# A change to a kernel

A Trainium2 kernel in Tile for eight cores. Each change is traced through the code before it is run; then its result is given, and at the end why.

## The inputs

From the reference program:

~~~python
D_MODEL = 1024
BATCH = 1
SEQ = 1024
DEPTH = 1
HEAD_DIM = 64
N_SB_HEADS = 6
DIL_GROUPS = ((128, 1), (512, 4), (2048, 16))
HG = 2
N_DIL_HEADS = HG * len(DIL_GROUPS)
N_X_HEADS = 4
N_MEM = 256
D_FF = 2816
N_BUCKETS = 32
MAX_DISTANCE = 2048
Q_BLOCK = 128
EPS = 1e-6
N_BRANCH = 3
SB_W = N_SB_HEADS * HEAD_DIM
DIL_W = N_DIL_HEADS * HEAD_DIM
DIL_OUT_W = HG * HEAD_DIM
X_W = N_X_HEADS * HEAD_DIM
IN_COLS = 3 * SB_W + 3 * DIL_W + X_W + N_BRANCH * D_MODEL
kernel_name = "hybrid_gated_stickbreak_dilated_memory_macaron"
_drawn_inputs = setup_float32
def setup_float32(seed: int = 0) -> dict:
    key = jax.random.key(0)
    ks = jax.random.split(key, 24)
    f32 = jnp.float32
    def w(k, shape, fan_in, mult=1.0):
        return jax.random.normal(k, shape, f32) * (mult * fan_in ** -0.5)
    def gain(k, shape):
        return 1.0 + 0.05 * jax.random.normal(k, shape, f32)
    return {
        "x": jax.random.normal(ks[0], (BATCH, SEQ, D_MODEL), f32),
        "mem": jax.random.normal(ks[1], (BATCH, N_MEM, D_MODEL), f32),
        "rel_bias": 0.2 * jax.random.normal(ks[2], (N_BUCKETS, N_DIL_HEADS), f32),
        "ffn1_norm": gain(ks[3], (DEPTH, D_MODEL)),
        "ffn1_w_gu": w(ks[4], (DEPTH, D_MODEL, 2 * D_FF), D_MODEL),
        "ffn1_w_down": w(ks[5], (DEPTH, D_FF, D_MODEL), D_FF),
        "mix_norm": gain(ks[6], (DEPTH, D_MODEL)),
        "mem_norm": gain(ks[7], (DEPTH, D_MODEL)),
        "w_in": w(ks[8], (DEPTH, D_MODEL, IN_COLS), D_MODEL),
        "w_mem_kv": w(ks[9], (DEPTH, D_MODEL, 2 * X_W), D_MODEL),
        "dil_q_gain": gain(ks[10], (DEPTH, HEAD_DIM)),
        "dil_k_gain": gain(ks[11], (DEPTH, HEAD_DIM)),
        "x_q_gain": gain(ks[12], (DEPTH, HEAD_DIM)),
        "x_k_gain": gain(ks[13], (DEPTH, HEAD_DIM)),
        "w_br_sb": w(ks[14], (DEPTH, SB_W, D_MODEL), SB_W),
        "w_br_dil": w(ks[15], (DEPTH, DIL_OUT_W, D_MODEL), DIL_OUT_W),
        "w_br_x": w(ks[16], (DEPTH, X_W, D_MODEL), X_W),
        "w_out": w(ks[17], (DEPTH, D_MODEL, D_MODEL), D_MODEL),
        "ffn2_norm": gain(ks[18], (DEPTH, D_MODEL)),
        "ffn2_w_gu": w(ks[19], (DEPTH, D_MODEL, 2 * D_FF), D_MODEL),
        "ffn2_w_down": w(ks[20], (DEPTH, D_FF, D_MODEL), D_FF),
    }
def setup_float32(seed=0):
    import zlib
    import numpy as np
    out = dict(_drawn_inputs(seed))
    spreads = {}
    factors = {'rel_bias': 26.037,
     'ffn1_norm': 2.728,
     'mem_norm': 8.0,
     'dil_q_gain': 8.0,
     'dil_k_gain': 8.0,
     'x_q_gain': 8.0,
     'x_k_gain': 8.0,
     'ffn2_norm': 3.089}
    for name, (base, spread) in spreads.items():
        noise = np.random.default_rng([zlib.crc32(name.encode()), seed]).standard_normal(out[name].shape)
        drawn = base * np.exp(spread * noise) if base else spread * noise
        out[name] = jnp.asarray(drawn.astype(out[name].dtype))
    for name, factor in factors.items():
        out[name] = (out[name] * factor).astype(out[name].dtype)
    return out
def setup_inputs():
    return {k: jnp.asarray(v).astype(jnp.bfloat16) for k, v in setup_float32(0).items()}
~~~

## The kernel

This version passes the check below. Parts that the changes do not touch are left out, as marked.

~~~python
import math
from contextlib import ExitStack
import ml_dtypes
import numpy as np
import concourse.bass as bass
import concourse.tile as tile
from concourse import mybir
F32 = mybir.dt.float32
F16 = mybir.dt.float16
BF16 = mybir.dt.bfloat16
ALU = mybir.AluOpType
ACT = mybir.ActivationFunctionType
AX = mybir.AxisListType
GROUPS = [list(range(8))]
EPS = 1e-6
NEG = -29952.0
HID = 1.0 / 32.0
SB_PAIRS = ((7, 0), (6, 1), (5, 2), (4, 3))
LINE16, LINE4, LINE1 = 255, 255, 79
N_LINES = LINE16 + 2 * LINE4 + 8 * LINE1
# ... lines 21 to 44 left out
def _consts():
    p = np.arange(128)
    eye = np.eye(128)
    f16 = np.concatenate([eye, eye[::-1], eye * 2 * HID], 1).astype(np.float16)
# ... lines 49 to 60 left out
def kernel(tc, ins, outs):
    with tc.manual_schedule(engines={mybir.EngineType.PE}):
        _body(tc, ins, outs)
def _body(tc, ins, outs):
    nc = tc.nc
    out = outs[0]
    x = ins["x"]
# ... lines 68 to 70 left out
    dmk = nc.inline_tensor(cmask, name="c_mask")
    doh = nc.inline_tensor(coh, name="c_oh")
    pid = nc.partition_id()
    sp, act, dve, pool, pe = nc.sync, nc.scalar, nc.vector, nc.gpsimd, nc.tensor
    SYNC = mybir.DependencyInfo(mybir.DependencyClass.Sync, mybir.DependencyReason.DATA)
    with ExitStack() as st:
        wp = st.enter_context(tc.sbuf_pool(name="wp", bufs=12))
        cp = st.enter_context(tc.sbuf_pool(name="cp", bufs=1))
        sm = st.enter_context(tc.sbuf_pool(name="sm", bufs=4))
        dr = st.enter_context(tc.tile_pool(name="dr", bufs=1, space=bass.MemoryType.DRAM))
        m2 = st.enter_context(tc.psum_pool(name="m2", bufs=2))
        tp = st.enter_context(tc.psum_pool(name="tp", bufs=2))
        ac = st.enter_context(tc.psum_pool(name="ac", bufs=1))
        def m2t(name):
# ... lines 85 to 92 stand in the diff
        nhalf = cp.tile([128, 16], F32, name="nhalf")
        dve.memset(nhalf[:], -0.5)
        def power(ms, cols, name):
            rr = sm.tile([128, cols], F32, name=name + "_rr", tag="rr%d" % cols, bufs=6)
            pool.tensor_tensor(rr[:], ms, nhalf[:, 0:cols], ALU.pow)
            return rr
        f1 = ExitStack()
        fp = f1.enter_context(tc.sbuf_pool(name="fp", bufs=1))
        fx = f1.enter_context(tc.sbuf_pool(name="fx", bufs=2))
        def x_tile(name, src):
            t = fx.tile([128, 1024], BF16, name=name, tag="xt", bufs=7)
            sp.dma_start(out=t[:], in_=src)
            return t
        def load_x(c):
# ... lines 107 to 109 left out
        cb = cp.tile([128, 624], BF16, name="cb")
        wsel, tri, nones, idb = cb[:, 0:240], cb[:, 240:368], cb[:, 368:496], cb[:, 496:624]
        idf = cp.tile([128, 384], F16, name="idf")
        ident, flip, ident16 = idf[:, 0:128], idf[:, 128:256], idf[:, 256:384]
        xts = {0: load_x(0)}
        act.dma_start(out=cb[:], in_=dbf[:, :])
        g1 = cp.tile([128, 8], BF16, name="g1")
        act.dma_start(out=g1[:], in_=ins["ffn1_norm"].rearrange("o (k p) -> p (o k)", p=128))
        wgu = ins["ffn1_w_gu"].rearrange("o (k p) c -> p (o k) c", p=128)
        wst = []
        for kh in range(2):
            t = wslot("wst")
            v = t[:, 0:2816].rearrange("p (k a c) -> p k a c", k=4, a=2)
            for ab in range(2):
                sp.dma_start(out=v[:, :, ab, :], in_=wgu[:, 4 * kh:4 * kh + 4, bass.ds(pid * 352 + 2816 * ab, 352)])
            wst.append(v)
            xts[kh + 1] = load_x(kh + 1)
        act.dma_start(out=idf[:], in_=d16[:, :])
        wd = fp.tile([128, 3, 1024], BF16, name="wd")
        wdd = ins["ffn1_w_down"]
# ... lines 130 to 133 left out
        g1f = cp.tile([128, 8], F32, name="g1f")
        dve.tensor_copy(g1f[:], g1[:])
        wab = fp.tile([128, 8, 2, 352], F16, name="wab")
        x_own = cp.tile([128, 1024], BF16, name="x_own")
        sp.dma_start(out=x_own[:], in_=x.rearrange("o (i r) d -> i (o r) d", r=8)[:, bass.ds(pid, 1), :].rearrange("i r d -> i (r d)"))
        bt = f1.enter_context(tc.sbuf_pool(name="bt", bufs=1))
# ... lines 140 to 143 left out
        sp.dma_start(out=rb[0:32, :], in_=ins["rel_bias"][:, :])
        gm = cp.tile([128, 8], BF16, name="gm")
        sp.dma_start(out=gm[:], in_=ins["mem_norm"].rearrange("o (k p) -> p (o k)", p=128))
        gx = cp.tile([128, 8], BF16, name="gx")
        sp.dma_start(out=gx[:], in_=ins["mix_norm"].rearrange("o (k p) -> p (o k)", p=128))
        g2 = cp.tile([128, 8], BF16, name="g2")
        sp.dma_start(out=g2[:], in_=ins["ffn2_norm"].rearrange("o (k p) -> p (o k)", p=128))
        hg = cp.tile([128, 4], BF16, name="hg")
        for j, n in enumerate(("dil_q_gain", "dil_k_gain", "x_q_gain", "x_k_gain")):
            for half in range(2):
                sp.dma_start(out=hg[64 * half:64 * half + 64, j:j + 1], in_=ins[n].rearrange("o d -> d o"))
        gk = cp.tile([128, 2], F32, name="gk")
        for j in range(2):
            dve.scalar_tensor_tensor(gk[:, j:j + 1], hg[:, 2 * j:2 * j + 1], 0.125, hg[:, 2 * j + 1:2 * j + 2], ALU.mult, ALU.mult)
        msk = cp.tile([128, 1, 16], BF16, name="msk")
        sp.dma_start(out=msk[:], in_=dmk[bass.ds(pid, 1), :, :].rearrange("o p j -> p o j"))
        win = ins["w_in"].rearrange("o (k p) c -> p (o k) c", p=128)
        def load_cols(src, segs, name, after=None):
# ... lines 162 to 164 left out
            for c0, w in segs:
                d = sp.dma_start(out=v[:, :, o:o + w], in_=src[:, :, c0:c0 + w])
                if after is not None:
                    tc.add_manual_dep(d.ins, after.ins.name, SYNC, reason="bulk loads paced behind the exchanges")
# ... lines 169 to 172 left out
        mems = [x_tile("mm%d" % mt, ins["mem"][0, mt * 128:(mt + 1) * 128, :]) for mt in range(2)]
        W = {}
        SEGS = {"A": [(384, 384), (1536, 128)], "B": [(1664, 256), (768, 256)], "C": [(1024, 128), (1920, 384)],
                "D": [(0, 384), (1152, 128)], "E": [(1280, 256), (2304, 256)]}
        for b in range(6):
            SEGS["G%d" % b] = [(2560 + 512 * b, 512)]
        def load_w(names, after):
            for n in names:
                if n == "mem":
                    W[n] = load_cols(ins["w_mem_kv"].rearrange("o (k p) c -> p (o k) c", p=128), [(0, 512)], "wkv", after)
                else:
                    W[n] = load_cols(win, SEGS[n], "w" + n, after)
                after = None
        dl = dr.tile([6, N_LINES], BF16, name="dl")
        bm = cp.tile([128, 2, 768], BF16, name="bm")
# ... lines 188 to 191 left out
        def bias_lines(j):
            n0, n1 = 512 * j, min(512 * j + 512, N_LINES)
            pl = tpt("pl", F32)
            pe.matmul(pl[0:6, 0:n1 - n0], rb[:], oh[:, n0:n1], start=True, stop=True)
            dve.tensor_copy(lines[:, n0:n1], pl[0:6, 0:n1 - n0])
# ... lines 197 to 208 left out
        mkT = cp.tile([128, 2, 256], F16, name="mkT")
        mv = cp.tile([128, 2, 256], F16, name="mv")
        mT = []
        mk_tiles = []
        def head_rr(src, H, name):
            sq = sm.tile([128, H, 64], F32, name=name + "_sq", tag="hn_sq", bufs=1, padded_shape=[128, 10, 64])
            act.activation(sq[:].rearrange("p h d -> p (h d)"), src, ACT.Square)
            ss = sm.tile([128, H], F32, name=name + "_hs", tag="hn_ss", bufs=3, padded_shape=[128, 10])
            dve.tensor_reduce(ss[:], sq[:], AX.X, ALU.add)
            dve.tensor_scalar(ss[:], ss[:], 1.0 / 64, EPS, ALU.mult, ALU.add)
            rr = power(ss[:], H, name)
            return rr[:].unsqueeze(2).broadcast_to([128, H, 64])
        def heads(ap):
            return ap.rearrange("p (h d) -> p h d", d=64)
        def mem_T(mt):
            junk = fx.tile([128, 1024], BF16, name="junk", tag="junk", bufs=1)
            ss = sm.tile([128, 1], F32, name="mss", tag="ss1")
            act.activation(junk[:], mems[mt][:], ACT.Square, scale=1.0 / 32, accum_out=ss[:])
            ms = sm.tile([128, 1], F32, name="mms", tag="ms1")
            dve.tensor_scalar(ms[:], ss[:], EPS, None, ALU.add)
            rm = power(ms[:], 1, "mem")
            mn = bt.tile([128, 1024], F16, name="mn", tag="mn", bufs=1)
            dve.tensor_scalar(mn[:], mems[mt][:], rm[:, 0:1], None, ALU.mult)
            pt = tpt("mpt")
            for k in range(8):
                pe.transpose(pt[:, k * 128:(k + 1) * 128], mn[:, k * 128:(k + 1) * 128], ident)
            t = bt.tile([128, 8, 128], F16, name="mT%d" % mt)
            dve.tensor_tensor(t[:], pt[:].rearrange("p (k t) -> p k t", k=8),
                              gm[:].unsqueeze(2).broadcast_to([128, 8, 128]), ALU.mult)
# ... lines 238 to 249 stand in the diff
            for mt in range(2):
                for j in range(2):
                    pe.transpose(pm[:, 256 * j + 128 * mt:256 * j + 128 * mt + 128], mk_tiles[mt][:, 128 * j:128 * j + 128], ident)
# ... lines 253 to 259 stand in the diff
            pt = tpt("pt", BF16)
            for k in range(8):
                pe.transpose(pt[:, k * 128:(k + 1) * 128], xt[:, k * 128:(k + 1) * 128], idb)
            t = fx.tile([128, 8, 128], BF16, name="xT", tag="xT", bufs=3)
            dve.tensor_copy(t[:].rearrange("p k t -> p (k t)"), pt[:])
            xT[c] = t
            junk = fx.tile([128, 1024], BF16, name="junk", tag="junk", bufs=1)
            ss = sm.tile([128, 1], F32, name="ss", tag="ss1")
            act.activation(junk[:], xt[:], ACT.Square, scale=1.0 / 32, accum_out=ss[:])
            ms = sm.tile([128, 2], F32, name="ms", tag="ms2")
            dve.tensor_scalar(ms[:, 0:1], ss[:], EPS, None, ALU.add)
            dve.tensor_scalar(ms[:, 1:2], ss[:], HID ** -2, EPS * HID ** -2, ALU.mult, ALU.add)
            rrs[c] = power(ms[:], 2, "f1")
        def f1_ab(c):
            ab = m2t("ab")
# ... lines 275 to 277 left out
            sl = fx.tile([128, 352], F32, name="sl", tag="sl", bufs=2)
            mark = act.activation(sl[:], ab[:, 0, 0:352], ACT.Silu, scale=rrs[c][:, 0:1])
            if PACE[c]:
                load_w(PACE[c], mark)
            if c == 6:
                bias_tables()
            h = fx.tile([128, 352], F16, name="h", tag="h", bufs=2)
            dve.scalar_tensor_tensor(h[:], ab[:, 1, 0:352], rrs[c][:, 1:2], sl[:], ALU.mult, ALU.mult)
            return h
        def f1_hT(c, h):
            ph = tpt("ph")
            for k in range(3):
                w = 128 if k < 2 else 96
                pe.transpose(ph[0:w, k * 128:(k + 1) * 128], h[:, k * 128:k * 128 + w], ident)
            hT = fx.tile([128, 3, 128], F16, name="hT", tag="hT", bufs=2)
            act.activation(hT[:, 0:2, :], ph[:, 0:256].rearrange("p (k t) -> p k t", k=2), ACT.Copy)
# ... lines 294 to 300 stand in the diff
                    pe.matmul(dn[:, j, :], hTs[c][0:w, k, :], wd[0:w, k, 512 * j:512 * j + 512], start=(k == 0), stop=(k == 2))
            snd = fx.tile([128, 2, 512], F16, name="snd", tag="snd", bufs=3)
            if c % 2:
                act.activation(flat(snd), flat(dn), ACT.Copy)
            else:
                dve.tensor_copy(flat(snd), flat(dn))
            cc.remote_dma_broadcast_einops(recv[c][:], flat(snd), remote_sem=cc.sems[c], rearrange="R (i S) f -> S (R i) f")
# ... lines 308 to 314 stand in the diff
            f1_T(0)
            f1_T(1)
            for k in range(8):
                dve.tensor_scalar(wab[:, k, :, :], wst[k // 4][:, k % 4, :, :], g1f[:, k:k + 1], None, ALU.mult)
            for c in range(8):
# ... lines 320 to 326 stand in the diff
                    f1_red(c - 4, cc)
                if c + 2 < 8:
                    f1_T(c + 2)
                if c in (3, 4, 5):
                    bias_lines(c - 3)
                if c in (6, 7):
                    mem_T(c - 6)
                f1_hT(c, h)
# ... lines 335 to 358 stand in the diff
                for k in range(4):
                    pe.transpose(pt[:, k * 128:(k + 1) * 128], hn[j][:, k * 128:(k + 1) * 128], ident)
                ev = dve.tensor_tensor(hT[:, 4 * j:4 * j + 4, :], pt[:, 0:512].rearrange("p (k t) -> p k t", k=4),
                                  gain[:, 4 * j:4 * j + 4].unsqueeze(2).broadcast_to([128, 4, 128]), ALU.mult)
# ... lines 363 to 375 stand in the diff
        sendV = at.tile([128, 512], BF16, name="sendV")
        sendV4 = at.tile([128, 128], BF16, name="sendV4")
        own16 = at.tile([128, 128], F16, name="own16")
        v16 = at.tile([128, 128], BF16, name="v16")
        allKs = at.tile([128, 8, 384], F16, name="allKs")
        allKd = at.tile([128, 8, 272], F16, name="allKd")
        allV = at.tile([128, 8, 512], BF16, name="allV")
        allV4 = at.tile([128, 8, 128], BF16, name="allV4")
        qT = at.tile([128, 8, 2, 128], F16, name="qT")
        kbs = at.tile([128, 384], F16, name="kbs")
        kbd = at.tile([128, 384], F16, name="kbd")
        qb = at.tile([128, 1024], F16, name="qb")
        gt = [at.tile([128, 1024], F16, name="gt%d" % b) for b in range(3)]
        pool.memset(allKd[:, :, 0:16], 0.0)
        pool.memset(qT[0:64, :, 1, :], 0.0)
        pool.memset(qT[64:128, :, 0, :], 0.0)
        with tc.collective(replica_groups=GROUPS, shared_outs=[allKs[:], allV[:], allKd[:], allV4[:]], sems=4) as cc:
            psK = m2t("psK")
# ... lines 394 to 407 stand in the diff
            cc.remote_dma_broadcast_einops(allV[:], sendV[:], remote_sem=cc.sems[1], repeat="R (b i) f -> S (R i) b f", sizes={"i": 16})
            dve.tensor_tensor(heads(kbd[:]), heads(kf[:, 384:768]), rr, ALU.mult)
            act.activation(sendV4[:], psV[:, 0, 256:384], ACT.Copy)
            psQ = m2t("psQ")
            proj(psQ, 0, W["D"])
            pt = tpt("ptkd")
            for j in range(3):
                pe.transpose(pt[:, 128 * j:128 * j + 128], kbd[:, 128 * j:128 * j + 128], ident)
            dve.tensor_scalar(sendKd[:], pt[:, 0:256], gk[:, 0:1], None, ALU.mult)
            cc.remote_dma_broadcast_einops(allKd[:, :, 16:272], sendKd[:], remote_sem=cc.sems[2], repeat="R p f -> S p R f")
            cc.remote_dma_broadcast_einops(allV4[:], sendV4[:], remote_sem=cc.sems[3], repeat="R p f -> S p R f")
            sent = cc.last_trigger
            for s, t in ((0, allKs), (1, allV), (2, allKd), (3, allV4)):
                cc.wait_inc(cc.sems[s], 16, acquire=[t[:]])
        act.activation(v16[:], psV[:, 0, 384:512], ACT.Copy)
        dve.tensor_scalar(own16[:], pt[:, 256:384], gk[:, 0:1], None, ALU.mult)
        def later(dst, src):
            d = sp.dma_start(out=dst, in_=src)
            tc.add_manual_dep(d.ins, sent.ins.name, SYNC, reason="bulk loads behind the exchange")
        load_w(("G4", "G5"), sent)
        wbr = wslot("wbr")[:].rearrange("p (k c) -> p k c", c=1024)
        later(wbr[:, 0:3, :], ins["w_br_sb"].rearrange("o (k p) c -> p (o k) c", p=128))
        later(wbr[:, 3:4, :], ins["w_br_dil"].rearrange("o (k p) c -> p (o k) c", p=128))
        wbx = wslot("wbx")[:, 0:2048].rearrange("p (k c) -> p k c", c=1024)
        later(wbx, ins["w_br_x"].rearrange("o (k p) c -> p (o k) c", p=128))
        wout = []
        for j in range(2):
            v = wslot("wout")[:].rearrange("p (k c) -> p k c", c=1024)
            later(v, ins["w_out"][0, 512 * j:512 * j + 512, :].rearrange("(k p) c -> p k c", p=128))
            wout.append(v)
        w2 = ins["ffn2_w_gu"].rearrange("o (k p) c -> p (o k) c", p=128)
        w2d = ins["ffn2_w_down"].rearrange("o (k p) c -> p (o k) c", p=128)
        wgu2, wdn2 = [], []
        def load_f2(lo, hi):
            for n in range(lo, hi):
                if n < 11:
                    v = wslot("w2gu")[:].rearrange("p (k a c) -> p k a c", k=8, a=2)
                    for a in range(2):
                        later(v[:, :, a, :], w2[:, :, 2816 * a + 256 * n:2816 * a + 256 * n + 256])
                    wgu2.append(v)
                else:
                    m = n - 11
                    nk = min(4, 22 - 4 * m)
                    v = wslot("w2d")[:].rearrange("p (k c) -> p k c", c=1024)
                    later(v[:, 0:nk, :], w2d[:, 4 * m:4 * m + nk, :])
                    wdn2.append(v)
        load_f2(0, 8)
        proj(psQ, 1, W["E"])
        qf = flat(psQ)
# ... lines 457 to 482 stand in the diff
            dve.tensor_reduce(mx[:], lg, AX.XY if three else AX.X, ALU.max, negate=True)
            su = sm.tile([128, 1], F32, name=name + "_su", tag="su")
            act.activation(dst.rearrange("p (a b) -> p a b", a=lg.shape[1]) if three else dst, lg, ACT.Exp,
                           bias=mx[:, 0:1], accum_out=su[:])
            rs = sm.tile([128, 1], F32, name=name + "_rs", tag="rs")
# ... lines 488 to 499 stand in the diff
            off = 0 if b == b1 else 128 - 16 * b1
            return g, off, 128 - 16 * b
        kbk = at.tile([128, 3, 8, 128], F16, name="kbk")
        for p in range(3):
            dve.tensor_copy(kbk[:, p, :, :].rearrange("p b (r i) -> p b r i", i=16),
                            allKs[:, :, 128 * p:128 * p + 128].rearrange("p r (b i) -> p b r i", i=16))
        def z_mm(dst, g):
            for n, b in enumerate(SB_PAIRS[g]):
# ... lines 508 to 514 stand in the diff
        def blk(t, b):
            _, off, nq = sb_cols(b)
# ... lines 517 to 544 stand in the diff
        dve.tensor_copy(kp4[:], allKd[:, bass.ds(par4, 1), 144:272].rearrange("p o t -> p (o t)"))
        vp4 = at.tile([128, 128], BF16, name="vp4")
        dve.tensor_copy(vp4[:], allV4[:, bass.ds(par4, 1), :].rearrange("p o t -> p (o t)"))
        pds = []
        def dil_logits(j, lg):
            for bk in range(2):
                pe.matmul(lg[:, bk, 0:384], flip, bm[:, j, 384 * bk:384 * bk + 384], start=True, stop=False, skip_group_check=True)
            for g in range(4):
                kk = allKd[:, :, 32 * g:32 * g + 48].rearrange("p r (b i) -> p b r i", i=16)
                pe.matmul(lg[32 * g:32 * g + 32, 0, 0:384], qT[:, 3, j, 32 * g:32 * g + 32], kk, start=False, stop=True, skip_group_check=True)
            pe.matmul(lg[:, 1, 0:128], qT[:, 4, j, :], sendKd[:, 128:256], start=False, stop=False, skip_group_check=True)
            pe.matmul(lg[:, 1, 128:256], qT[:, 4, j, :], kp4[:], start=False, stop=False, skip_group_check=True)
            pe.matmul(lg[:, 1, 256:384], qT[:, 5, j, :], own16[:], start=False, stop=True, skip_group_check=True)
            pd = at.tile([128, 768], F16, name="pd%d" % j)
            softmax_rows(lg[:, :, 0:384], pd[:], "d%d" % j)
            pds.append(pd)
        def dil_out(j, pod):
            pdt = tpt("pdt")
            for b in range(6):
                pe.transpose(pdt[:, 128 * b:128 * b + 128], pds[j][:, 128 * b:128 * b + 128], ident)
            pdT = at.tile([128, 6, 128], F16, name="pdT", tag="pdT")
            dve.tensor_copy(pdT[:].rearrange("p b t -> p (b t)"), pdt[:, 0:768])
            o = pod[64 * j:64 * j + 64, 0:128]
            pe.matmul(o, sendV4[:, 64 * j:64 * j + 64], pdT[:, 3, :], start=True, stop=False, skip_group_check=True)
            pe.matmul(o, vp4[:, 64 * j:64 * j + 64], pdT[:, 4, :], start=False, stop=False, skip_group_check=True)
            pe.matmul(o, v16[:, 64 * j:64 * j + 64], pdT[:, 5, :], start=False, stop=False, skip_group_check=True)
            for g in range(4):
                for b in range(3):
                    k = 2 * g - 1 + b
# ... lines 574 to 580 stand in the diff
                h = 2 * hp + par
                for mt in range(2):
# ... lines 583 to 590 stand in the diff
        def add_P(g, gs):
            for b in SB_PAIRS[g]:
                _, off, nq = sb_cols(b)
                for b_ in SB_PAIRS[gs]:
                    if b_ < b:
# ... lines 596 to 619 stand in the diff
            for g in range(3):
                add_P(g, gs)
        end_P(0)
        end_P(1)
# ... lines 624 to 636 stand in the diff
            for b in SB_PAIRS[g]:
                _, off, nq = sb_cols(b)
                for h in range(6):
                    hp, par = h // 2, h % 2
                    pe.matmul(pos[64 * par:64 * par + 64, 128 * hp + 128 - nq:128 * hp + 128], allV[:, b, 64 * h:64 * h + 64],
                              blk(aT[g][:], b)[:, h, :], start=first[par], stop=True, skip_group_check=True)
# ... lines 643 to 657 stand in the diff
        av(3)
# ... lines 659 to 689 stand in the diff
        hTT = f2.tile([128, 22, 128], F16, name="hTT")
        hs = []
        def f2_ab(n):
            ab = m2t("ab2")
            for k in range(8):
                pe.matmul(ab[:, 0, :], hT2[:, k, :], wgu2[n][:, k, :, :].rearrange("p a c -> p (a c)"), start=(k == 0), stop=(k == 7))
            sl = f2.tile([128, 256], F32, name="sl2", tag="sl2", bufs=2)
            act.activation(sl[:], ab[:, 0, 0:256], ACT.Silu)
            h = f2.tile([128, 256], F16, name="h2", tag="h2", bufs=2)
            dve.scalar_tensor_tensor(h[:], ab[:, 0, 256:512], HID, sl[:], ALU.mult, ALU.mult)
            hs.append(h)
        def f2_hT(n):
            ph = tpt("ph2")
            for k in range(2):
                pe.transpose(ph[:, k * 128:(k + 1) * 128], hs[n][:, k * 128:(k + 1) * 128], ident)
            dve.tensor_copy(hTT[:, 2 * n:2 * n + 2, :].rearrange("p k t -> p (k t)"), ph[:, 0:256])
        for n in range(11):
            f2_ab(n)
            if n:
                f2_hT(n - 1)
# ... lines 710 to 726 stand in the diff
                sp.dma_start(out=ov[:, :, 256 * q:256 * q + 256], in_=yg[q][:])
~~~

## The check

Each version is built for the chip and then run in the instruction-level simulator with its race detector on. The run must end, and the outputs must be finite and agree with the reference within bounds. A version can fail by a data race, a semaphore race, a deadlock, NaN or inf, wrong values, a read of memory that it has not written, or a refusal by the build. The simulator fills memory that was never written with NaN and refuses most reads of bytes that still belong to an earlier tile. Tile gives a tile its slot at its first write; tiles of one tag take their slots in the order in which the code first writes them, while other ready work may be reordered; a deadlock over slots is found when the kernel is built. The race detector takes semaphore waits and drains, with what follows from them, as order. Queue order serves between TensorE's matmuls and transposes, except in the row-tile case below; on another engine it does not order a compute instruction's write after an earlier compute instruction's read, whatever the distance. It also counts as data races, when nothing orders them, two engines on one PSUM bank and 32-partition quadrant, reads included; two matmuls from different row tiles of one tiling mode into one bank and quadrant; and two Pool instructions in which different Q7 cores both read or both write the same 16 partitions, the cores being counted from each operand's start partition. A wait on an engine's compute instruction covers its earlier compute instructions. Most reads of SBUF or PSUM bytes last written under another tensor's name are refused, padding included.

## Change 1, to the kernel above

~~~diff
--- before.py
+++ after.py
@@ -85,8 +85,8 @@
             return m2.tile([128, 2, 512], F32, name=name, tag="m2")
         def tpt(name, dt=F16):
             return tp.tile([128, 512 if dt == F32 else 1024], dt, name=name, tag="tp")
-        def act_t(name):
-            return ac.tile([128, 2, 512], F32, name=name, tag="ac")
+        def act_t(name, j):
+            return ac.tile([128, 512], F32, name="%s%d" % (name, j), tag="ac%d" % j)
         def flat(t):
             return t[:].rearrange("p a b -> p (a b)")
         act.preload_act_table_set("silu_and_others")
@@ -238,12 +238,12 @@
             mT.append(t)
         def mem_kv(mt, pk):
             for k in range(8):
-                pe.matmul(pk[:, 0, :], mT[mt][:, k, :], W["mem"][:, k, :], start=(k == 0), stop=(k == 7))
+                pe.matmul(pk[:, mt, :], mT[mt][:, k, :], W["mem"][:, k, :], start=(k == 0), stop=(k == 7))
         def mem_post(mt, pk):
-            rr = head_rr(pk[:, 0, 0:256], 4, "mk%d" % mt)
+            rr = head_rr(pk[:, mt, 0:256], 4, "mk%d" % mt)
             mk = cp.tile([128, 256], F16, name="mk%d" % mt)
-            dve.tensor_tensor(heads(mk[:]), heads(pk[:, 0, 0:256]), rr, ALU.mult)
-            act.activation(mv[:, mt, :], pk[:, 0, 256:512], ACT.Copy)
+            dve.tensor_tensor(heads(mk[:]), heads(pk[:, mt, 0:256]), rr, ALU.mult)
+            act.activation(mv[:, mt, :], pk[:, mt, 256:512], ACT.Copy)
             mk_tiles.append(mk)
         def mem_kT():
             pm = tpt("pm")
@@ -253,7 +253,7 @@
             act.activation(mkT[:].rearrange("p j t -> p (j t)"), pm[:, 0:512], ACT.Copy, scale=gk[:, 1:2])
         PACE = (("A",), ("B",), ("C", "mem"), ("D",), ("E", "G0"), ("G1",), (), ())
         recv = [fp.tile([128, 1024], F16, name="recv%d" % c) for c in range(8)]
-        red = m2t("red")
+        red = [act_t("red", j) for j in range(2)]
         xT, rrs, hTs = {}, {}, {}
         def f1_T(c):
             xt = xts[c]
@@ -294,7 +294,7 @@
             act.activation(hT[0:96, 2, :], ph[0:96, 256:384], ACT.Copy)
             hTs[c] = hT
         def f1_dn(c, cc):
-            dn = act_t("dn")
+            dn = m2t("dn")
             for j in range(2):
                 for k in range(3):
                     w = 128 if k < 2 else 96
@@ -308,7 +308,7 @@
         def f1_red(c, cc):
             cc.wait_inc(cc.sems[c], 16, acquire=[recv[c][:]])
             for j in range(2):
-                last = pe.matmul(red[:, j, :], wsel[:, 112 - 16 * c:240 - 16 * c], recv[c][:, 512 * j:512 * j + 512],
+                last = pe.matmul(red[j][:], wsel[:, 112 - 16 * c:240 - 16 * c], recv[c][:, 512 * j:512 * j + 512],
                           start=False, stop=(c == 7), skip_group_check=True)
             return last
         with tc.collective(replica_groups=GROUPS, shared_outs=[r[:] for r in recv], sems=8) as cc:
@@ -320,7 +320,7 @@
                 h = f1_ab(c)
                 if c == 3:
                     for j in range(2):
-                        pe.matmul(red[:, j, :], ident16, x_own[:, 512 * j:512 * j + 512], start=True, stop=False, skip_group_check=True)
+                        pe.matmul(red[j][:], ident16, x_own[:, 512 * j:512 * j + 512], start=True, stop=False, skip_group_check=True)
                 if c >= 1:
                     f1_dn(c - 1, cc)
                 if c >= 4:
@@ -335,24 +335,24 @@
             f1_red(4, cc)
             f1_red(5, cc)
             f1_dn(7, cc)
-            pk = [m2t("pk"), act_t("pk")]
-            mem_kv(0, pk[0])
+            pk = m2t("pk")
+            mem_kv(0, pk)
             f1_red(6, cc)
             load_w(("G2", "G3"), f1_red(7, cc))
-            mem_kv(1, pk[1])
+            mem_kv(1, pk)
         x1 = cp.tile([128, 1024], F32, name="x1")
         ap_ = ExitStack()
         def norm_T(src, gain, div, name):
-            junk = cp.tile([128, 2, 512], BF16, name=name + "_junk", tag="njunk")
-            ss = sm.tile([128, 2], F32, name=name + "_ss", tag="nss")
-            for j in range(2):
-                act.activation(junk[:, j, :], src[:, j, :], ACT.Square, scale=1.0 / 32, accum_out=ss[:, j:j + 1])
+            junk = [cp.tile([128, 512], BF16, name=name + "_junk%d" % j, tag="njunk%d" % j) for j in range(2)]
+            ss = [sm.tile([128, 1], F32, name=name + "_ss%d" % j, tag="nss") for j in range(2)]
+            act.activation(junk[0][:], src[0], ACT.Square, scale=1.0 / 32, accum_out=ss[0][:])
+            dve.scalar_tensor_tensor(junk[1][:], src[1], 1.0 / 1024, src[1], ALU.mult, ALU.mult, accum_out=ss[1][:])
             ms = sm.tile([128, 1], F32, name=name + "_ms", tag="ms1")
-            dve.scalar_tensor_tensor(ms[:], ss[:, 0:1], EPS / div ** 2, ss[:, 1:2], ALU.add, ALU.add)
+            dve.scalar_tensor_tensor(ms[:], ss[0][:], EPS / div ** 2, ss[1][:], ALU.add, ALU.add)
             r = power(ms[:], 1, name)
             hn = [cp.tile([128, 512], F16, name=name + "_hn%d" % j, tag="nhn%d" % j) for j in range(2)]
-            behind = [dve.tensor_scalar(hn[0][:], src[:, 0, :], r[:, 0:1], None, ALU.mult),
-                      act.activation(hn[1][:], src[:, 1, :], ACT.Copy, scale=r[:, 0:1])]
+            behind = [dve.tensor_scalar(hn[0][:], src[0], r[:, 0:1], None, ALU.mult),
+                      act.activation(hn[1][:], src[1], ACT.Copy, scale=r[:, 0:1])]
             hT = cp.tile([128, 8, 128], F16, name=name + "_T", tag="nT")
             for j in range(2):
                 pt = tpt("npt")
@@ -363,13 +363,17 @@
                 behind.append(ev)
             return hT, behind
         with tc.high_priority():
-            hT, behind = norm_T(red, gx, 0.5 / HID, "n1")
+            hT, behind = norm_T([t[:] for t in red], gx, 0.5 / HID, "n1")
         with tc.issue_after(behind[-1].ins), tc.issue_after(behind[1].ins):
-            dve.tensor_scalar(x1[:], flat(red), 0.5 / HID, None, ALU.mult)
+            for j in range(2):
+                dve.tensor_scalar(x1[:, 512 * j:512 * j + 512], red[j][:], 0.5 / HID, None, ALU.mult)
+            mem_post(0, pk)
+            mem_post(1, pk)
         f1.close()
         at = ap_.enter_context(tc.sbuf_pool(name="at", bufs=1, reuse_waits="tile"))
-        def proj(ps, j, wv):
-            for k in range(8):
+        act.preload_act_table_set("natural_log_exp_and_others")
+        def proj(ps, j, wv, k0=0, k1=8):
+            for k in range(k0, k1):
                 pe.matmul(ps[:, j, :], hT[:, k, :], wv[:, k, :], start=(k == 0), stop=(k == 7))
         sendKs = at.tile([128, 384], F16, name="sendKs")
         sendKd = at.tile([128, 256], F16, name="sendKd")
@@ -394,14 +398,15 @@
             proj(psK, 0, W["A"])
             kf = flat(psK)
             act.activation(kbs[:], kf[:, 0:384], ACT.Copy)
-            proj(psK, 1, W["B"])
+            proj(psK, 1, W["B"], 0, 4)
+            ptks = tpt("ptks")
+            for j in range(3):
+                pe.transpose(ptks[:, 128 * j:128 * j + 128], kbs[:, 128 * j:128 * j + 128], ident)
+            proj(psK, 1, W["B"], 4, 8)
+            dve.tensor_copy(sendKs[:], ptks[:, 0:384])
             rr = head_rr(kf[:, 384:768], 6, "kd")
-            pt = tpt("ptks")
-            for j in range(3):
-                pe.transpose(pt[:, 128 * j:128 * j + 128], kbs[:, 128 * j:128 * j + 128], ident)
-            dve.tensor_copy(sendKs[:], pt[:, 0:384])
             cc.remote_dma_broadcast_einops(allKs[:], sendKs[:], remote_sem=cc.sems[0], repeat="R p f -> S p R f")
-            psV = m2t("psV")
+            psV = act_t("psV", 0)[:].unsqueeze(1)
             proj(psV, 0, W["C"])
             act.activation(sendV[:, 0:256], kf[:, 768:1024], ACT.Copy)
             act.activation(sendV[:, 256:512], psV[:, 0, 0:256], ACT.Copy)
@@ -457,26 +462,21 @@
         act.activation(qb[:, 0:384], qf[:, 0:384], ACT.Copy, scale=0.125)
         rr = head_rr(qf[:, 384:1024], 10, "q")
         dve.tensor_tensor(heads(qb[:, 384:1024]), heads(qf[:, 384:1024]), rr, ALU.mult)
-        mem_post(0, pk[0])
-        mem_post(1, pk[1])
-        def gate(br, pg):
-            for j in range(2):
-                proj(pg, j, W["G%d" % (2 * br + j)])
-            return act.activation(gt[br][:], flat(pg), ACT.Tanh, scale=0.5)
-        gate(0, act_t("pg"))
+        def gate(br, j):
+            pg = act_t("pg", j)
+            proj(pg[:].unsqueeze(1), 0, W["G%d" % (2 * br + j)])
+            ge = at.tile([128, 512], F32, name="ge", tag="ge", bufs=2)
+            act.activation(ge[:], pg[:], ACT.Exp, scale=-1.0)
+            act.activation(ge[:], ge[:], ACT.Ln, bias=1.0)
+            act.activation(gt[br][:, 512 * j:512 * j + 512], ge[:], ACT.Exp, scale=-1.0)
+        gate(0, 1)
+        gate(0, 0)
         pq = tpt("pq")
         for j in range(8):
             pe.transpose(pq[:, 128 * j:128 * j + 128], qb[:, 128 * j:128 * j + 128], ident)
         pqv = pq[:].rearrange("p (j t) -> p j t", j=8)
         dve.tensor_copy(qT[0:64, :, 0, :], pqv[0:64, :, :])
         act.activation(qT[64:128, :, 1, :], pqv[64:128, :, :], ACT.Copy)
-        gate(1, m2t("pg"))
-        mem_kT()
-        last_tanh = gate(2, act_t("pg"))
-        with tc.issue_after(last_tanh.ins):
-            tab = act.preload_act_table_set("natural_log_exp_and_others")
-        order = tc.issue_after(tab.ins)
-        order.__enter__()
         def softmax_rows(lg, dst, name):
             three = len(lg.shape) == 3
             mx = sm.tile([128, 1], F32, name=name + "_mx", tag="mx")
@@ -488,12 +488,13 @@
             dve.reciprocal(rs[:], su[:])
             dve.tensor_scalar(dst, dst, rs[:, 0:1], None, ALU.mult)
         ox = at.tile([128, 2, 128], F16, name="ox")
-        lx = m2t("lx")
-        for h in range(4):
-            pe.matmul(lx[:, h // 2, 256 * (h % 2):256 * (h % 2) + 256], qT[:, 6 + h // 2, h % 2, :], mkT[:, h // 2, :], start=True, stop=True)
         pxp = at.tile([128, 4, 256], F16, name="pxp")
-        for h in range(4):
-            softmax_rows(lx[:, h // 2, 256 * (h % 2):256 * (h % 2) + 256], pxp[:, h, :], "x%d" % h)
+        def x_logits():
+            lx = m2t("lx")
+            for h in range(4):
+                pe.matmul(lx[:, h // 2, 256 * (h % 2):256 * (h % 2) + 256], qT[:, 6 + h // 2, h % 2, :], mkT[:, h // 2, :], start=True, stop=True)
+            for h in range(4):
+                softmax_rows(lx[:, h // 2, 256 * (h % 2):256 * (h % 2) + 256], pxp[:, h, :], "x%d" % h)
         def sb_cols(b):
             g = [i for i, pr in enumerate(SB_PAIRS) if b in pr][0]
             b1, b2 = SB_PAIRS[g]
@@ -508,7 +509,7 @@
                 _, off, nq = sb_cols(b)
                 for h in range(6):
                     c0 = 144 * (h % 3) + off
-                    pe.matmul(dst[:, h // 3, c0:c0 + nq], kbk[:, h // 2, b, :], qT[:, h // 2, h % 2, 16 * b:128],
+                    pe.matmul(dst[h // 3][:, c0:c0 + nq], kbk[:, h // 2, b, :], qT[:, h // 2, h % 2, 16 * b:128],
                               start=(n == 0 and h % 3 == 0), stop=True, skip_group_check=True)
         spb = [at.tile([128, 2, 432], BF16, name="spb%d" % g) for g in range(4)]
         aT = [at.tile([128, 2, 432], BF16, name="aT%d" % g) for g in range(4)]
@@ -517,28 +518,36 @@
             return t.rearrange("p a (h c) -> p (a h) c", h=3)[:, :, off:off + nq]
         def soft(g):
             z = m2t("z")
-            z_mm(z, g)
+            z_mm([z[:, 0, :], z[:, 1, :]], g)
             zv = z[:, :, 0:432]
             e = flat(spb[g])
             act.activation(spb[g][:], zv, ACT.Exp)
-            dve.tensor_copy(aT[g][:], zv)
-            dve.tensor_scalar(e, e, 3.0e38, None, ALU.min)
+            if g % 2:
+                act.activation(aT[g][:], zv, ACT.Copy)
+            else:
+                dve.tensor_copy(aT[g][:], zv)
             act.activation(e, e, ACT.Ln, bias=1.0)
-            dve.tensor_tensor(e, e, flat(aT[g]), ALU.max)
+            dve.scalar_tensor_tensor(e, e, 128.0, flat(aT[g]), ALU.min, ALU.max)
             for b in SB_PAIRS[g]:
                 v = blk(spb[g][:], b)[:, :, 0:16]
                 dve.tensor_tensor(v, v, msk[:].broadcast_to([128, 6, 16]), ALU.mult)
+        def x_T():
+            pxt = tpt("pxt")
+            for h in range(4):
+                for mt in range(2):
+                    j = 2 * h + mt
+                    pe.transpose(pxt[:, 128 * j:128 * j + 128], pxp[:, h, 128 * mt:128 * mt + 128], ident)
+            dve.tensor_copy(pxT[:].rearrange("p j t -> p (j t)"), pxt[:])
+        pxT = at.tile([128, 8, 128], F16, name="pxT")
         soft(0)
+        mem_kT()
         soft(1)
-        pxt = tpt("pxt")
-        for h in range(4):
-            for mt in range(2):
-                j = 2 * h + mt
-                pe.transpose(pxt[:, 128 * j:128 * j + 128], pxp[:, h, 128 * mt:128 * mt + 128], ident)
-        pxT = at.tile([128, 8, 128], F16, name="pxT")
-        dve.tensor_copy(pxT[:].rearrange("p j t -> p (j t)"), pxt[:])
+        gate(1, 0)
         soft(2)
+        gate(1, 1)
         soft(3)
+        x_logits()
+        gate(2, 0)
         od = at.tile([128, 128], F16, name="od")
         par4 = (pid + 4) % 8
         kp4 = at.tile([128, 128], F16, name="kp4")
@@ -574,7 +583,9 @@
                     if k >= 0:
                         pe.matmul(pod[64 * j:64 * j + 64, 32 * g:32 * g + 32], allV[:, k, 384 + 64 * j:448 + 64 * j],
                                   pdT[:, b, 32 * g:32 * g + 32], start=False, stop=True, skip_group_check=True)
-        dil_logits(0, act_t("lg"))
+        dil_logits(0, m2t("lg"))
+        x_T()
+        gate(2, 1)
         pox = tpt("pox", F32)
         for par in range(2):
             for hp in range(2):
@@ -583,8 +594,10 @@
                     pe.matmul(pox[64 * par:64 * par + 64, 128 * hp:128 * hp + 128], mv[:, mt, 64 * h:64 * h + 64],
                               pxT[:, 2 * h + mt, :], start=(hp == 0 and mt == 0), stop=(mt == 1), skip_group_check=True)
         act.activation(ox[:].rearrange("p a t -> p (a t)"), pox[:, 0:256], ACT.Copy)
-        dil_logits(1, act_t("lg"))
+        dil_logits(1, m2t("lg"))
         Ps = {}
+        def halves(t):
+            return [t[:, j, :] for j in range(2)]
         def new_P(g, t):
             Ps[g] = t
             z_mm(t, g)
@@ -596,24 +609,25 @@
                         continue
                     _, o_, n_ = sb_cols(b_)
                     for hb in range(2):
-                        pv = Ps[g][:, hb, 0:432].rearrange("p (h c) -> p h c", h=3)
+                        pv = Ps[g][hb][:, 0:432].rearrange("p (h c) -> p h c", h=3)
                         sv = spb[gs][:, hb, :].rearrange("p (h c) -> p h c", h=3)[:, :, o_:o_ + n_]
                         pe.matmul(pv[:, :, off + nq - n_:off + nq], tri if b_ == b else nones, sv,
                                   start=False, stop=True, skip_group_check=True)
         def end_P(g):
-            act.activation(aT[g][:], Ps[g][:, :, 0:432], ACT.Exp)
+            for hb in range(2):
+                act.activation(aT[g][:, hb, :], Ps[g][hb][:, 0:432], ACT.Exp)
             for b in SB_PAIRS[g]:
                 v = blk(aT[g][:], b)[:, :, 0:16]
                 dve.scalar_tensor_tensor(v, v, 2.0, msk[:].broadcast_to([128, 6, 16]), ALU.min, ALU.mult)
-        new_P(0, m2t("P"))
-        new_P(1, m2t("P"))
+        new_P(0, halves(m2t("P")))
+        new_P(1, halves(m2t("P")))
         pod = tpt("pod", F32)
         add_P(0, 0)
         add_P(1, 0)
         dil_out(0, pod)
         add_P(0, 1)
         add_P(1, 1)
-        new_P(2, act_t("P"))
+        new_P(2, [act_t("P", j) for j in range(2)])
         for gs in range(2):
             add_P(2, gs)
         for gs in range(2, 4):
@@ -624,13 +638,13 @@
         end_P(2)
         dil_out(1, pod)
         act.activation(od[:], pod[:, 0:128], ACT.Copy)
-        new_P(3, m2t("P"))
+        new_P(3, halves(m2t("P")))
         for gs in range(4):
             add_P(3, gs)
         end_P(3)
         def branch(br, src, wv, nk, pb, j):
             for k in range(nk):
-                pe.matmul(pb[:, j, :], src(k), wv[:, k, 512 * j:512 * j + 512], start=(k == 0), stop=(k == nk - 1))
+                pe.matmul(pb[j], src(k), wv[:, k, 512 * j:512 * j + 512], start=(k == 0), stop=(k == nk - 1))
         pos = tpt("pos", F32)
         first = [True, True]
         def av(g):
@@ -643,15 +657,17 @@
                     first[par] = False
         t12 = at.tile([128, 2, 512], F16, name="t12")
         tx = at.tile([128, 2, 512], F16, name="tx")
-        pb = m2t("pbx")
+        pb = halves(m2t("pbx"))
         for j in range(2):
             branch(2, lambda k: ox[:, k, :], wbx, 2, pb, j)
-        dve.scalar_tensor_tensor(flat(tx), gt[2][:], 1.0, flat(pb), ALU.add, ALU.mult)
+        for j in range(2):
+            dve.tensor_tensor(tx[:, j, :], gt[2][:, 512 * j:512 * j + 512], pb[j], ALU.mult)
         av(0)
-        pb = act_t("pbd")
+        pb = [act_t("pbd", j)[:] for j in range(2)]
         for j in range(2):
             branch(1, lambda k: od[:], wbr[:, 3:4, :], 1, pb, j)
-        dve.scalar_tensor_tensor(flat(t12), gt[1][:], 1.0, flat(pb), ALU.add, ALU.mult)
+        for j in range(2):
+            dve.tensor_tensor(t12[:, j, :], gt[1][:, 512 * j:512 * j + 512], pb[j], ALU.mult)
         dve.tensor_tensor(flat(t12), flat(t12), flat(tx), ALU.add)
         av(1)
         av(2)
@@ -659,31 +675,30 @@
         osb = at.tile([128, 3, 128], F16, name="osb")
         act.activation(osb[:, 0:2, :].rearrange("p a t -> p (a t)"), pos[:, 0:256], ACT.Copy)
         dve.tensor_copy(osb[:, 2, :], pos[:, 256:384])
-        order.__exit__(None, None, None)
-        pb = m2t("pbs")
+        pb = [m2t("pbs")[:, 0, :] for j in range(2)]
         mg = at.tile([128, 2, 512], F16, name="mg")
         mT2 = at.tile([128, 8, 128], F16, name="mgT")
         for j in range(2):
             branch(0, lambda k: osb[:, k, :], wbr, 3, pb, j)
             t = mg[:, j, :]
-            dve.scalar_tensor_tensor(t, gt[0][:, 512 * j:512 * j + 512], 1.0, pb[:, j, :], ALU.add, ALU.mult)
+            dve.tensor_tensor(t, gt[0][:, 512 * j:512 * j + 512], pb[j], ALU.mult)
             dve.tensor_tensor(t, t, t12[:, j, :], ALU.add)
-        po = m2t("po")
+        po = [act_t("po", j) for j in range(2)]
         for kh in range(2):
             pt = tpt("pmg")
             for k in range(4):
                 pe.transpose(pt[:, k * 128:(k + 1) * 128], mg[:, kh, k * 128:(k + 1) * 128], ident)
-            act.activation(mT2[:, 4 * kh:4 * kh + 4, :].rearrange("p k t -> p (k t)"), pt[:, 0:512], ACT.Copy, scale=0.5)
+            act.activation(mT2[:, 4 * kh:4 * kh + 4, :].rearrange("p k t -> p (k t)"), pt[:, 0:512], ACT.Copy)
         for kh in range(2):
             for j in range(2):
                 for k in range(4):
-                    pe.matmul(po[:, j, :], mT2[:, 4 * kh + k, :], wout[kh][:, k, 512 * j:512 * j + 512],
+                    pe.matmul(po[j][:], mT2[:, 4 * kh + k, :], wout[kh][:, k, 512 * j:512 * j + 512],
                               start=(kh == 0 and k == 0), stop=(kh == 1 and k == 3), skip_group_check=True)
-        x2 = cp.tile([128, 2, 512], F32, name="x2")
+        x2 = [cp.tile([128, 512], F32, name="x2_%d" % j) for j in range(2)]
         for j in range(2):
-            dve.tensor_tensor(x2[:, j, :], po[:, j, :], x1[:, 512 * j:512 * j + 512], ALU.add)
+            dve.tensor_tensor(x2[j][:], po[j][:], x1[:, 512 * j:512 * j + 512], ALU.add)
         load_f2(8, 17)
-        hT2, _ = norm_T(x2, g2, 1.0, "n2")
+        hT2, _ = norm_T([t[:] for t in x2], g2, 1.0, "n2")
         act.preload_act_table_set("silu_and_others")
         ap_.close()
         f2 = st.enter_context(tc.sbuf_pool(name="f2", bufs=1, reuse_waits="tile"))
@@ -710,17 +725,14 @@
         yt = [f2.tile([128, 256], BF16, name="yt%d" % q) for q in range(4)]
         yg = [f2.tile([128, 8, 256], BF16, name="yg%d" % q) for q in range(4)]
         ov = out.rearrange("o (i r) d -> i (o r) d", r=8)
-        acc = {}
         with tc.collective(replica_groups=GROUPS, shared_outs=[y[:] for y in yg], sems=4) as cc:
             for q in range(4):
-                if q % 2 == 0:
-                    acc[q // 2] = act_t("yacc") if q == 0 else m2t("yacc2")
-                a = acc[q // 2][:, q % 2, 0:256]
+                a = (act_t("yacc", q) if q < 2 else tpt("yacc", F32))[:, 0:256]
                 for k in range(22):
                     if q == 0 and k == 20:
                         f2_hT(10)
                     pe.matmul(a, hTT[:, k, :], wdn2[k // 4][:, k % 4, 256 * q:256 * q + 256], start=(k == 0), stop=(k == 21))
-                dve.scalar_tensor_tensor(yt[q][:], a, 0.5 / HID, x2[:, q // 2, 256 * (q % 2):256 * (q % 2) + 256], ALU.mult, ALU.add)
+                dve.scalar_tensor_tensor(yt[q][:], a, 0.5 / HID, x2[q // 2][:, 256 * (q % 2):256 * (q % 2) + 256], ALU.mult, ALU.add)
                 cc.remote_dma_broadcast_einops(yg[q][:], yt[q][:], remote_sem=cc.sems[q], repeat="R p f -> S p R f")
             for q in range(4):
                 cc.wait_inc(cc.sems[q], 16, acquire=[yg[q][:]])
~~~

### Trace

1. Hunks in order.
 - `act_t(name, j)`: `ac` holds two one-bank tags, `ac0` and `ac1`, instead of one two-bank tag.
 - `mem_kv`/`mem_post`: one `pk` tile, bank `mt`.
 - `red` becomes two `ac` tiles; `dn` moves to `m2`.
 - `norm_T`: lists of halves; the second sum of squares moves to VectorE with `accum_out`.
 - `x1` is split; `mem_post` and the exp/ln table preload move earlier.
 - `proj` gains `k0, k1`; the `ptks` transposes sit between two halves of B; `psV` goes to `ac0`.
 - `gate` works per half by Exp, Ln, Exp; `x_logits`, `x_T` and `mem_kT` move; `order` is removed.
 - `soft`: the clamp moves after Ln, at 128.
 - `lg`, the `P` tiles, `pb`, `po`, `x2` and the `yacc` tiles change pool or shape.

2. PSUM space. `m2` has 2 slots of 2 banks, 4 banks. `tp` has 2 slots of 1 bank, 2 banks. `ac0` and `ac1` add 2. The total is 8 of 8 banks, as the old sum was.

3. Does PE's written order deadlock on `m2` in the first phase? First writes run ab0, ab1, dn0, ab2, dn1, ..., ab7, dn6, dn7, pk. With two slots, ab2 waits for ab0's readers (`sl`, `h`) and dn1 waits for ab1's, which precede it. `pk` takes dn6's slot after its `snd` copy. `psK` takes dn7's. `psQ` needs `pk` released; `mem_post(0, pk)` and `mem_post(1, pk)` now come before it and need only matmuls already issued. Closed.

4. `ac0`/`ac1`: `red` is first written at c = 3 with `start=True`, one bank each, and later matmuls use `start=False`. The next `ac0` user is `psV`, waiting for red[0]'s readers in `norm_T` and `x1`. Then come gate(0,0), gate(1,0), gate(2,0), P2, pbd, po and yacc. `ac1` runs red[1], gate(0,1), gate(1,1), gate(2,1), P2, pbd, po, yacc. Each predecessor's readers depend only on earlier PE work; `v16` frees `psV`. No cycle.

5. Later `m2` order: z0, z1, z2, z3, lx, lg0, lg1, P0, P1, P3, pbx, pbs, pbs. lg1 waits for lx's softmax, P0 for lg0's, P3 for `end_P(0)`. The two `pbs` tiles take P3's and pbx's slots after `end_P(3)` and the `tx` products. All of these are written before the waiting matmul.

6. `norm_T` for n1. `src` is `[t[:] for t in red]`, so `src[1]` is PSUM, bank `ac1`. The new line is `dve.scalar_tensor_tensor(junk[1][:], src[1], 1.0 / 1024, src[1], ALU.mult, ALU.mult, accum_out=ss[1][:])`. Are its operands legal? The immediate is no tensor, but in0 and in1 are both PSUM tensors. The Trainium skill's PSUM page says a VectorE instruction may take at most one tensor input from PSUM; given two, the second is read as zeros with no error reported. The exceptions are pointer scalars and the MATCH_VALUE_LOAD pairs; this instruction is neither.

7. Effect. With in1 = 0, each product is (red/1024)·0 = 0, so `ss[1]` = 0. The next line, `ms = ss[0] + EPS/div² + ss[1]`, then holds only columns 0 to 511. The two halves of a row have similar power, so `ms` is about half and r = ms^-0.5 about 1.41 times too large. Both `hn[0]` and `hn[1]` take r, so `hT` is about 1.41 times too large.

8. Does a later normalisation absorb it? `head_rr` rescales the dilated and memory queries and keys. The stick-breaking logits do not pass through it: `kbs` is a plain Copy and `qb[:, 0:384]` a scaled Copy, so z is about doubled. Gate inputs and every V from `sendV` grow by 1.41. Nothing divides these out before `w_out`. All of it stays finite. For n2, `src` is `x2`, SBUF, where two inputs in one quadrant are legal.

9. `soft`: Exp, Ln with bias 1, then `min 128, max z`. For z between about 89 and 128 with an infinite Exp the result would be 128 instead of z. `mix_norm` is not scaled up and the logit carries 0.125, so z is of order one, at most doubled by step 7. That range is out of reach.

10. `gate`: exp(-ln(1 + exp(-x))) is the sigmoid, formerly 0.5·(1 + tanh(x/2)). The `ALU.add` of 1.0 is gone from all three products, and `scale=0.5` is gone from the `mT2` Copy. The factors agree. `ge` has two slots, its in-place steps all on ScalarE under Tile's tracking.

11. Reads after moves. `mk_tiles` is filled by `mem_post` before `mem_kT`; `mkT` is written before `x_logits`; `pxp` before `x_T`; `pxT` before `pox`. `pxT` is bound before `x_T()` is called. z's 432 columns are full, since each pair's widths sum to 144, three heads a bank.

12. `wslot`: `wp` has 12 buffers; its definition is left out. Twelve loads run wst, wst, A, B, C, mem, D, E, G0 to G3; G4, G5 and what follows reuse them. If slots return in that order, w2gu 6 and 7 wait for G4 and G5, read in gate(2,0) and gate(2,1). Those gates need no later load.

13. Bank conflicts: first `norm_T` reads are ACT on `ac0` and DVE on `ac1`. The swapped `hn` reads meet same-bank readers within one tile, which Tile serialises. The `ptks` transposes use a `tp` bank, apart from psK's open group.

14. Final half: `a` is bank `ac0`, `ac1`, then `tp`. `f2_hT(10)` takes a `tp` slot in q = 0 and is evacuated by DVE. `x2[q // 2]` slices match the 256-column quarters.

15. Weighing. The slot, order and algebra checks close. The two-PSUM operand in n1 is certain on every schedule, and by the stated engine behaviour it loses half the sum of squares silently. No printed line shows a build check against it, so a refusal is the second possibility, and a simulator that reads both operands would let it pass. The forecast is finite but wrong outputs.

Verdict before the run: it gives wrong values (chance of passing: 27 in 100).

### Result

The version was refused by the build.

~~~text
AssertionError: scalar_tensor_tensor: in0 and in1 cannot both be in PSUM; an instruction reads at most one non-scalar input from PSUM (copy one to SBUF first)
~~~

## Trying a fix

Step 6 found this. For n1 the message's `in0` and `in1` are both `src[1]`, PSUM tile `red[1]`, in the new sum-of-squares line. One factor must come from SBUF; `junk[1]` can hold it before receiving the products, keeping the sum on VectorE.

~~~diff
--- before.py
+++ after.py
@@ -347,5 +347,6 @@
             ss = [sm.tile([128, 1], F32, name=name + "_ss%d" % j, tag="nss") for j in range(2)]
             act.activation(junk[0][:], src[0], ACT.Square, scale=1.0 / 32, accum_out=ss[0][:])
-            dve.scalar_tensor_tensor(junk[1][:], src[1], 1.0 / 1024, src[1], ALU.mult, ALU.mult, accum_out=ss[1][:])
+            dve.tensor_copy(junk[1][:], src[1])
+            dve.scalar_tensor_tensor(junk[1][:], junk[1][:], 1.0 / 1024, src[1], ALU.mult, ALU.mult, accum_out=ss[1][:])
             ms = sm.tile([128, 1], F32, name=name + "_ms", tag="ms1")
             dve.scalar_tensor_tensor(ms[:], ss[0][:], EPS / div ** 2, ss[1][:], ALU.add, ALU.add)
~~~

The instruction now reads one PSUM tensor for n1 and none for n2, and no other printed VectorE line takes two from PSUM. No tile is added. Rounding one factor to BF16 barely moves a sum over 512 squares, and the in-place write is elementwise, with Tile ordering the copy before it. The remaining risk is a later fault behind the refusal, in `accum_out`, the moved tiles or the removed `order`; a pass is likelier. Chance of passing: 77 in 100.

The patched version passed the check.

The pass confirms that the in-place form builds and that its values, with one factor rounded to BF16, stay within the bounds; the patched version was not run on a chip. The patch cures the fault and keeps the second sum on VectorE. It gives up one full-precision factor and adds a copy that the sum waits for, also for n2, where both inputs already lay in SBUF. No other printed line needs the same repair.

## Why change 1 failed

The deciding rule is that a VectorE instruction, the MATCH_VALUE_LOAD pairs aside, reads at most one non-scalar input from PSUM; the Trainium skill's PSUM page gives the limit, and the build asserts it. Before the change both halves of the sum went through `act.activation` with `ACT.Square`, which has one tensor input, so `red` could stay in PSUM.

On a chip. The build refuses this version, so no program exists and nothing reaches a chip.

The trace in hindsight. Step 6 found the instruction and the rule. Steps 7 and 8 then took the page's silent zeros as the outcome, and step 15 set refusal second because "No printed line shows a build check against it". That treated the absence of a printed assertion as evidence, although the check names a refusal by the build among the failures, and both operand memories are known while building. Taking that outcome first would have given the refusal. The page's zeros with no error describe what the engine does with such an instruction; here the builder rejects it before it exists. The factor 1.41 in steps 7 and 8 therefore describes a program that was never made.

Step 3 pairs the first slots wrongly. In its own order ab0, ab1, dn0, ab2, dn1 with two slots, dn0 follows ab0, ab2 follows ab1 and dn1 follows dn0. Each waits for readers of earlier matmuls, so its conclusion stands. The patched version passed with the slots, the gates and the clamp as change 1 left them, so the check found no second fault behind the refusal.

To carry over. When a change gives a VectorE instruction two tensor inputs, as by moving a sum of squares from a one-input activation, look up the memory of both at every call of the helper. Two tensor inputs in PSUM, pointer scalars and the inputs of the MATCH_VALUE_LOAD pairs not counted, are an illegal operand pair, which this builder refuses.
